# A change to a kernel

A Trainium2 kernel in raw Bass. Each change is traced through the code before it is run; then its result is given, and at the end why.

## The inputs

From the reference program:

~~~python
D_MODEL = 1024
BATCH = 1
SEQ = 1024
DEPTH = 1
MLA_HEADS = 8
MLA_NOPE = 64
MLA_ROPE = 32
MLA_V = 64
MLA_QK = MLA_NOPE + MLA_ROPE
MLA_Q_RANK = 256
MLA_KV_RANK = 128
RET_HEADS = 4
RET_DK = 64
RET_DV = 128
CHUNK = 128
Q_BLOCK = 128
D_FF = 4 * D_MODEL
ROPE_BASE = 10000.0
EPS = 1e-5
MLA_WIDTH = MLA_HEADS * MLA_V
RET_WIDTH = RET_HEADS * RET_DV
MIX_WIDTH = MLA_WIDTH + RET_WIDTH
ALPHA = (2.0 * DEPTH) ** 0.25
BETA = (8.0 * DEPTH) ** -0.25
IN_SPLITS = (MLA_Q_RANK, MLA_KV_RANK, MLA_ROPE,
             RET_HEADS * RET_DK, RET_HEADS * RET_DK, RET_WIDTH, RET_WIDTH)
IN_WIDTH = sum(IN_SPLITS)
IN_OFFSETS = tuple(int(v) for v in np.cumsum(IN_SPLITS)[:-1])
DEPTH_2 = 2
GRID_W = 64
CTX_LEN = 256
EPS_2 = 1e-6
A_WIDTH = D_MODEL // 2
A_CONV_W = 31
B_GROUPS = 4
B_WIDTH = D_MODEL // 2
B_GROUP_DIM = B_WIDTH // B_GROUPS
C_WIDTH = D_MODEL // 2
C_CONV_W = 3
HEAD_DIM = 64
N_Q_HEADS = (D_MODEL // 2) // HEAD_DIM
N_KV_HEADS = max(N_Q_HEADS // 4, 1)
WINDOW = 128
def setup_inputs(seed=0):
    out = dict(first_inputs(seed))
    for name, value in second_inputs(seed + 1).items():
        if name != "x":
            out[name + "_2"] = value
    return out
def setup_inputs(seed=0):
    import zlib
    import numpy as np
    out = dict(_drawn_inputs(seed))
    spreads = {}
    factors = {'ln_in_b': 2.671,
     'b_ada': 5.873,
     'mla_q_norm': 8.0,
     'w_uq': 7.744,
     'mla_kv_norm': 8.0,
     'ret_gn_g': 8.0,
     'ret_gn_b': 8.0,
     'ln1_b': 2.723,
     'ln2_b': 2.805,
     'ctx_2': 44.679,
     'c_ctx_2': 3.06,
     'e_norm_2': 8.0,
     'e_b_mod_2': 5.225,
     'e_a_conv_b_2': 8.0,
     'e_a_ln_g_2': 8.0,
     'e_a_ln_b_2': 8.0,
     'e_a_pw_b_2': 8.0,
     'o_norm_2': 7.707,
     'o_b_mod_2': 3.638,
     'o_sink_2': 8.0,
     'final_norm_2': 24.638}
    for name, (base, spread) in spreads.items():
        noise = np.random.default_rng([zlib.crc32(name.encode()), seed]).standard_normal(out[name].shape)
        drawn = base * np.exp(spread * noise) if base else spread * noise
        out[name] = __import__('jax').numpy.asarray(drawn.astype(out[name].dtype))
    for name, factor in factors.items():
        out[name] = (out[name] * factor).astype(out[name].dtype)
    return out
~~~

## The kernel

This version passes the check below. Parts that the changes do not touch are left out, as marked.

~~~python
from contextlib import ExitStack
import concourse.bass as bass
import numpy as np
from concourse import mybir
F32 = mybir.dt.float32
F32R = mybir.dt.float32r
BF16 = mybir.dt.bfloat16
I32 = mybir.dt.int32
ALU = mybir.AluOpType
ACT = mybir.ActivationFunctionType
AX = mybir.AxisListType
P = 128
D = 1024
KT = D // P
# ... lines 15 to 21 stand in the diff
N_Q, HEAD = 8, 64
GRID_W = 64
CONV_W = 31
PAD = CONV_W // 2
EPS_1, EPS_2 = 1e-5, 1e-6
ALPHA = 2.0 ** 0.25
IN_KR = 320
# ... lines 29 to 39 left out
VEC, _at = {}, 0
for _name, _n in VEC_PARTS:
    VEC[_name] = _at
    _at += _n
N_VEC = _at
def shape_constants():
# ... lines 46 to 93 left out
    for length in (SEQ, CTX):
        tiles = []
        for parity in range(2):
            for m in range(length // 2 // P):
                l = 2 * (m * P + np.arange(P)) + parity
                a = 2 * np.pi * (np.outer(l, np.arange(length // 2)) % length) / length
                tiles.append(np.concatenate([np.cos(a), np.sin(a)], 1))
        out[f"dft_{length}"] = np.concatenate(tiles).astype(np.float32)
    return out
def mask_constants():
    q, k = np.arange(P)[:, None], np.arange(P)[None, :]
    return np.concatenate([np.eye(P), np.where(k > q, NEG, 0.0), np.where(k < q, NEG, 0.0)], 1).astype(np.float32)
# ... lines 106 to 112 stand in the diff
        current = [0]
        def S(name):
            mine = named.setdefault(current[0], {})
            if name not in mine:
                mine[name] = banks_of_signals[current[0] % 2][len(mine)]
            return mine[name]
        def whole(name):
            return ctx.enter_context(nc.semaphore(name))
# ... lines 121 to 124 left out
        X = at("X", [P, KT, SEQ], F32, 0)
        RAW = [at(f"RAW{s}", [P, KT, P], F32, 32 * kb + 4 * kb * s) for s in range(2)]
        WH = [at(f"WH{s}", [P, KT, P], F32R, 40 * kb + 4 * kb * s) for s in range(2)]
        WL = [at(f"WL{s}", [P, KT, P], F32R, 48 * kb + 4 * kb * s) for s in range(2)]
        small = [56 * kb]
        def keep(name, shape, dt):
            n = int(np.prod(shape[1:])) * (2 if dt == BF16 else 4)
            t = at(name, shape, dt, small[0])
            small[0] += (n + 31) // 32 * 32
            return t
        IDENT = keep("IDENT", [P, P], F32)
        ONES = keep("ONES", [P, P], F32)
        MASKS = keep("MASKS", [P, 3 * P], BF16)
        V = keep("V", [P, N_VEC], F32)
        MODA = keep("MODA", [P, 48], F32)
        MODE = keep("MODE", [P, 24, 2], F32)
        MODO = keep("MODO", [P, 24, 2], F32)
        CACT = keep("CACT", [P, 8], F32)
        C2ACT = keep("C2ACT", [P, 8, 2], F32)
        GS = keep("GS", [P, 2, 8, 2], F32)
        KC = keep("KC", [P, CTX], F32)
        VC = keep("VC", [P, 2, P], F32)
        BNS = keep("BNS", [P, 8, 4, 6], F32)
        MV = keep("MV", [P, 32, 2], F32)
        SD = keep("SD", [P, 32], F32)
        RS = keep("RS", [P, 32], F32)
        assert small[0] <= 64 * kb, small[0]
        z0 = small[0]
        assert base + z0 + 144 * kb <= 229368, base + z0 + 144 * kb
        def Z(name, shape, dt, offset_kb):
            return at(name, shape, dt, z0 + int(offset_kb * kb))
        HH = Z("HH", [P, KT, SEQ], F32R, 80)
        HL = Z("HL", [P, KT, SEQ], F32R, 112)
        T32 = [Z(f"T32_{s}", [P, SEQ], F32, 72 + 4 * s) for s in range(2)]
        G = [ctx.enter_context(nc.psum_tensor(f"G{s}", [P, 1024], F32)) for s in range(2)]
        M = [ctx.enter_context(nc.psum_tensor(f"M{s}", [P, 1024], F32)) for s in range(2)]
        raw_loaded = [whole(f"raw_loaded{s}") for s in range(2)]
        raw_used = [whole(f"raw_used{s}") for s in range(2)]
        w_split = [whole(f"w_split{s}") for s in range(2)]
        unit_done = [whole(f"unit_done{s}") for s in range(2)]
        unit_freed = [whole(f"unit_freed{s}") for s in range(2)]
        left = {k: whole(f"stages_left_by_{k}") for k in ("act", "pe", "dve")}
        w_high = whole("w_high")
        split_begun = whole("split_begun")
        q_half = whole("q_half")
        moved = whole("moved")
        def vec(name, i=0, n=1):
            return V[:, VEC[name] + i:VEC[name] + i + n]
        stages = []
        count = {"raw": 0, "unit": 0, "dma": 0}
        def stage(name, progs, raw=None, units=0, dmas=(), per_unit=1):
            n_raw = sum(2 * n for n, _ in raw or [])
            stages.append(dict(name=name, progs=progs, raw=raw or [], r0=count["raw"], u0=count["unit"],
                               units=units, per_unit=per_unit, dmas=list(dmas), dma_end=count["dma"] + 16 * len(dmas)))
            count["raw"] += n_raw
            count["unit"] += units
            count["dma"] += 16 * len(dmas)
        def info(name):
            return next(s for s in stages if s["name"] == name)
        def cols(w, c0):
            return lambda s, i: w[:, bass.ds(c0 + i * 256 + s * P, P)].rearrange("(k p) n -> p k n", p=P)
        def load_unit(sp, r2, s, src, view):
            need(sp, raw_used[s], r2)
            sp.dma_start(view, src).then_inc(raw_loaded[s], 16)
        def split_unit(pool, s, r2, u2):
            pool.wait_ge(raw_loaded[s], r2 * 16 + 16)
            need(pool, unit_done[s], u2)
            pool.sem_inc(split_begun, 1)
            pool.tensor_scalar(WH[s][:], RAW[s][:], 1.0, 0.0, ALU.mult, ALU.add).then_inc(w_high, 1)
            pool.wait_ge(w_high, u2 * 2 + s + 1)
            need(pool, w_split[s], u2)
            pool.tensor_tensor(WL[s][:], RAW[s][:], WH[s][:].bitcast(F32), ALU.subtract).then_inc(w_split[s], 1)
            pool.wait_ge(w_split[s], u2 + 1)
            pool.sem_inc(raw_used[s], 1)
# ... lines 199 to 201 left out
        def gemm_unit(pe, s, u2, T, acts, order=range(KT), ready=None):
            hi, lo = acts
# ... lines 204 to 216 left out
        def lead_in(name, T, signal, tiles=range(KT), freed=None):
            def first_unit(pe):
                ready = {k: (S(signal), i + 1) for i, k in enumerate(tiles)}
                if freed:
                    pe.wait_ge(S(freed[0]), freed[1])
                gemm_unit(pe, 0, info(name)["u0"] // 2, T, (HH, HL),
                          [k for k in range(KT) if k not in ready] + list(tiles), ready)
            return first_unit
        def gemm_pairs(pe, u0, n_pairs, T, acts, after=None, led=False):
# ... lines 226 to 232 left out
        def turns(eng, n, body):
            body(0)
            if n > 1:
                with eng.Fori(1, n) as i:
                    body(i)
        def need(eng, signal, value):
            if not isinstance(value, int) or value > 0:
                eng.wait_ge(signal, value)
        def unit_ready(eng, U):
            eng.wait_ge(unit_done[U % 2], U // 2 + 1)
        MP = Z("MP", [P, KT, P], F32, 72)
        MS = [Z(f"MS{s}", [P, 2, P], F32, 76 + s) for s in range(2)]
        def mod_begin(dve):
            dve.sem_inc(S("mod_rows"), 1)
            for s in range(2):
                dve.sem_inc(S(f"mod_read{s}"), 1)
# ... lines 249 to 260 left out
        def mod_sum(pe, s, n, width):
            pe.wait_ge(S(f"mod_part{s}"), n + 1)
            pe.wait_ge(S(f"mod_read{s}"), n + 1)
            for c in range(width):
                m = pe.matmul(M[s][:, c:c + 1], MS[s][:, c, :], ONES[:, 0:1], start=True, stop=True)
            m.then_inc(S(f"mod_sum{s}"), 1)
        def mod_add(dve, s, n, dst, bias):
            dve.wait_ge(S(f"mod_sum{s}"), n + 1)
            dve.tensor_scalar(dst, M[s][:, 0:dst.shape[-1]], bias, None, ALU.add).then_inc(S(f"mod_read{s}"), 1)
# ... lines 270 to 285 left out
        def h_act(act, tag, ready, T, src, scale, shift, hh=None):
            for f in range(KT):
                act.wait_ge(ready, f + 1)
                if f >= 2:
                    act.wait_ge(S(tag + "_lo"), f - 1)
                act.activation(T32[f % 2][:, :T], src(f), ACT.Identity, bias=shift(f),
                               scale=scale(f)).then_inc(S(tag + "_t32"), 1)
                act.wait_ge(S(tag + "_t32"), f + 1)
                act.activation(HH[:, f, :T], T32[f % 2][:, :T], ACT.Copy).then_inc(S(tag + "_hi"), 1)
        def h_low(dve, tag, f, T):
            dve.wait_ge(S(tag + "_hi"), f + 1)
            dve.tensor_tensor(HL[:, f, :T], T32[f % 2][:, :T], HH[:, f, :T].bitcast(F32),
                              ALU.subtract).then_inc(S(tag + "_lo"), 1)
# ... lines 299 to 338 left out
            dve.tensor_tensor(MODA[:, 0:16], G[0][:, 0:16], vec("b_ada", 0, 16), ALU.add).then_inc(S("mod_in"), 1)
# ... lines 340 to 349 left out
            dve.tensor_tensor(MODA[:, 16:24], G[1][:, 0:8], vec("b_ada", 16, 8), ALU.add).then_inc(S("mod_in"), 1)
# ... lines 351 to 661 left out
        VH = [Z(f"VH{s}", [P, NT, MLA_V], F32, 48 + 2 * s) for s in range(2)]
# ... lines 663 to 667 left out
        SCALE_M = MLA_QK ** -0.5
        causal, before = MASKS[:, P:2 * P], MASKS[:, 2 * P:3 * P]
        identb = MASKS[:, 0:P]
        PARTS = [("q", 0), ("q", 1), ("swap", 0), ("k", 0), ("swap", 1), ("k", 1), ("v", 0)]
        N_PARTS = len(PARTS)
        PART = M[1][:, 512:1024]
        MNEG, MSUM, MRDEN, MMAX = [Z(n, [P, 2, NT], F32, 95.5 + 0.0625 * j)
# ... lines 675 to 836 left out
        def turn_stage(tag, att, tile0, gate=None, tmp=None):
# ... lines 838 to 859 left out
            def act_(act):
                for j in range(4):
                    act.wait_ge(S(tag + "_out"), j + 1)
                    act.activation(HH[:, tile0 + j, :], tmp[j % 2][:], ACT.Copy).then_inc(S(tag + "_hi"), 1)
# ... lines 864 to 869 left out
        NSQ = [Z(f"NSQ{s}", [P, SEQ], F32, 4 * s) for s in range(2)]
        NR = Z("NR", [P, SEQ], F32, 8)
        def out_stage(name, w, T, X_, gate, led, squares, first_ada=None):
            along = first_ada is not None
            def gather(dve, f):
                src = [NSQ[i % 2][:, :T] if squares else X_[:, i, :T] for i in range(KT)]
                if squares:
                    dve.wait_ge(S(name + "_sq"), f + 1)
                else:
                    U = info(name)["u0"] + f
# ... lines 880 to 886 left out
            def dve_(dve):
# ... lines 888 to 901 left out
            def act_(act):
                u0 = info(name)["u0"]
                for f in range(KT if squares else 0):
                    act.wait_ge(unit_freed[(u0 + f) % 2], (u0 + f) // 2 + 1)
                    if f >= 2:
                        act.wait_ge(S(name + "_acc"), max(f - 2, 1))
                    act.activation(NSQ[f % 2][:, :T], X_[:, f, :T], ACT.Square).then_inc(S(name + "_sq"), 1)
            def pe_(pe):
                gemm_pairs(pe, info(name)["u0"], 4, T, (HH, HL), led=True,
                           after=late_sum if along else None)
                if along:
                    mod_sum(pe, 1, 3, 1)
            def sp_(sp, r0):
                with_ada(sp, r0, KT, lambda j: w[:, j * P:(j + 1) * P].rearrange("(k p) n -> p k n", p=P), first_ada)
            progs = dict(lead=lead_in(name, T, *led), pe=pe_, dve=dve_, act=act_)
            if along:
# ... lines 918 to 925 stand in the diff
            for k in range(len(tiles)):
                if ready:
                    pe.wait_ge(ready, k + 1)
                for n in range(nt):
                    m = pe.matmul(dst[:, n * w:(n + 1) * w], ONES[:], tiles[k][:, n * w:(n + 1) * w],
                                  start=(k == 0), stop=(k == len(tiles) - 1))
# ... lines 932 to 934 left out
        def norm_stage(tag, X_, T, mean, eps, finish_dve, finish_act, n_tiles=KT, sq=NSQ, r=NR, gathered=False,
                       dmas=()):
            tiles = [X_[:, f, :T] for f in range(n_tiles)]
            width = n_tiles * P
            squares = mean or not gathered
            def pe_(pe):
                if mean:
                    ones_sum(pe, M[0], T, [r] if gathered else tiles).then_inc(S(tag + "_mean"), 1)
                if squares:
                    ones_sum(pe, M[1], T, [sq[k % 2] for k in range(n_tiles)], ready=S(tag + "_sq"),
                             used=S(tag + "_squ")).then_inc(S(tag + "_var"), 1)
                else:
                    ones_sum(pe, M[1], T, [r]).then_inc(S(tag + "_var"), 1)
            def dve_(dve):
                if mean:
                    dve.wait_ge(S(tag + "_mean"), 1)
                    for f in range(n_tiles):
                        dve.scalar_tensor_tensor(out=tiles[f], in0=M[0][:, :T], scalar=-1.0 / width, in1=tiles[f],
                                                 op0=ALU.mult, op1=ALU.add).then_inc(S(tag + "_c"), 1)
                dve.wait_ge(S(tag + "_sd"), 1)
                dve.reciprocal(r[:, :T], r[:, :T]).then_inc(S(tag + "_r"), 1)
                dve.wait_ge(S(tag + "_r"), 1)
                finish_dve(dve, tag, r)
            def act_(act):
                for f in range(n_tiles if squares else 0):
                    if mean:
                        act.wait_ge(S(tag + "_c"), f + 1)
                    if f >= 2:
                        act.wait_ge(S(tag + "_squ"), f - 1)
                    act.activation(sq[f % 2][:, :T], tiles[f], ACT.Square).then_inc(S(tag + "_sq"), 1)
                act.wait_ge(S(tag + "_var"), 1)
                act.activation(r[:, :T], M[1][:, :T], ACT.Sqrt, bias=vec(eps), scale=1.0 / width)\
# ... lines 967 to 1099 stand in the diff
            def dve_(dve, tag, r):
                for f in range(KT + 1):
                    if f < KT:
                        if f >= 2:
                            dve.wait_ge(S(tag + "_t32"), f - 1)
                        dve.tensor_tensor(XN[f % 2][:], X_[:, f, :T], r[:, :T], ALU.mult).then_inc(S(tag + "_xn"), 1)
                    if f:
                        h_low(dve, tag, f - 1, T)
            def act_(act, tag):
                h_act(act, tag, S(tag + "_xn"), T, lambda f: XN[f % 2][:], lambda f: GS[:, layer, f, c:c + 1],
                      lambda f: mod[:, f, c:c + 1])
# ... lines 1111 to 1114 left out
        def even_layer(tag, X_, T, c, r_known=None):
            rms_h(tag + "n", X_, T, 0, c, gathered=False, r_known=r_known)
            w = T + 2 * PAD
            U = Z(tag + "U", [P, 4, w], F32, 0)
            GA = Z(tag + "GA", [P, 4, T], F32, 17)
            VB = Z(tag + "VB", [P, 4, T], F32, 33)
            GB = Z(tag + "GB", [P, 4, T], F32, 49)
# ... lines 1122 to 1126 left out
            def conv(dve, a, b):
                for q in range(a, b):
                    j, k = divmod(q, CONV_W)
                    src, wk = U[:, j, k:k + T], V[:, VEC["conv_w"] + j * CONV_W + k:VEC["conv_w"] + j * CONV_W + k + 1]
# ... lines 1131 to 1182 left out
            FW = Z(tag + "FW", [P, 4, P], F32, 96)
            DFTD = Z(tag + "DFTD", [P, 256], F32, 98)
# ... lines 1185 to 1288 left out
            stage(fn, dict(act=fo_act, pe=fo_pe, dve=fo_dve, sp_free=fo_sp), raw=[(n_tok // 2, None)],
                  dmas=[(FW[:], A["e_b_fw"].rearrange("g d e -> d g e")), (DFTD[:], A["dft_d"])])
            def ln_dve(dve, t_, r):
                for j in range(4):
                    dve.tensor_tensor(U[:, j, 0:T], U[:, j, 0:T], r[:, :T], ALU.mult).then_inc(S(t_ + "_xn"), 1)
            def ln_act(act, t_):
                for j in range(4):
                    act.wait_ge(S(t_ + "_xn"), j + 1)
                    act.activation(U[:, j, 0:T], U[:, j, 0:T], ACT.Silu, bias=vec("a_ln_b", j),
                                   scale=vec("a_ln_g", j)).then_inc(S(t_ + "_s"), 1)
# ... lines 1299 to 1302 left out
            def pw_pe(pe):
                r0 = info(pn)["r0"]
# ... lines 1305 to 1313 left out
            def pw_dve(dve):
                r0 = info(pn)["r0"]
                for j in range(4):
                    dve.wait_ge(raw_used[j % 2], (r0 + j) // 2 + 1)
                    dve.scalar_tensor_tensor(out=GA[:, j, :], in0=G[j % 2][:, :T], scalar=vec("pw_b", j),
                                             in1=GA[:, j, :], op0=ALU.add, op1=ALU.mult).then_inc(S(pn + "_g"), 1)
                    dve.wait_ge(S(pn + "_hi"), j + 1)
                    dve.tensor_tensor(HL[:, j, :T], GA[:, j, :], HH[:, j, :T].bitcast(F32),
                                      ALU.subtract).then_inc(S(pn + "_lo"), 1)
            def pw_act(act):
                for j in range(4):
                    act.wait_ge(S(pn + "_g"), j + 1)
                    act.activation(HH[:, j, :T], GA[:, j, :], ACT.Copy).then_inc(S(pn + "_hi"), 1)
            def pw_sp(sp, r0):
                for j in range(4):
                    load_unit(sp, (r0 + j) // 2, j % 2,
                              A["e_a_pw_w"][:, j * P:(j + 1) * P].rearrange("(k p) n -> p k n", p=P),
                              RAW[j % 2][:, 0:4, :])
            stage(pn, dict(act=pw_act, pe=pw_pe, dve=pw_dve, sp_free=pw_sp), raw=[(2, None)])
            out_stage(tag + "out", A["e_w_out"], T, X_, lambda f: MODE[:, 16 + f, c:c + 1],
                      (pn + "_lo", range(4), (pn + "_g", 3)), squares=True)
# ... lines 1335 to 1341 stand in the diff
                for f in range(2 * q, 2 * q + 2):
                    for t in range(2):
                        m = pe.transpose(M[q % 2][:, 256 * (f % 2) + t * P:256 * (f % 2) + (t + 1) * P],
                                         CT[:, t, f * P:(f + 1) * P], IDENT[:])
                m.then_inc(S("cin_tr"), 1)
        def cin_dve(dve):
# ... lines 1348 to 1351 left out
        def cin_act(act):
            act.wait_ge(S("er_sum"), 1)
            act.activation(ER[:], G[0][:], ACT.Sqrt, bias=vec("eps2"), scale=1.0 / D).then_inc(S("er_sd"), 1)
# ... lines 1355 to 1378 left out
        SX = Z("SX", [P, 4, SEQ + 2], F32, 0)
        CB = Z("CB", [P, 4, SEQ], F32, 16.25)
        OQ = Z("OQ", [P, 4, SEQ], F32, 32.25)
        OK = Z("OK", [P, SEQ], F32, 48.25)
        OV = Z("OV", [P, SEQ], F32, 52.25)
# ... lines 1384 to 1389 left out
        def odd_act(act):
            u0 = info("odd")["u0"]
            for j in range(26):
                kind = odd_units[j][0]
# ... lines 1394 to 1451 left out
        WC, WS = Z("WC", [P, SEQ], F32, 96), Z("WS", [P, SEQ], F32, 100)
        OTMP = Z("OTMP", [P, SEQ], F32, 104)
        SWAPW = Z("SWAPW", [P, P], F32, 108)
# ... lines 1455 to 1484 left out
            def low(j):
                src, hi, lo = split_parts(j)
                dve.wait_ge(S("oj_hi"), j + 1)
                dve.tensor_tensor(lo, src, hi[:].bitcast(F32), ALU.subtract).then_inc(S("oj_lo"), 1)
# ... lines 1489 to 1536 left out
        WNEG, WSUM, WSINK, WRDEN = [Z(n, [P, 2, N_Q], F32, 106 + 0.0625 * i)
# ... lines 1538 to 1540 left out
        SCALE_W = HEAD ** -0.5
# ... lines 1542 to 1762 left out
        "ln1_g": tiles(g["ln1_g"]), "ln1_b": tiles(g["ln1_b"]), "ln2_g": tiles(g["ln2_g"]),
        "ln2_b": tiles(g["ln2_b"]), "e_norm": tiles(g["e_norm_2"]), "o_norm": tiles(g["o_norm_2"]),
        "b_ada": tiles(g["b_ada"]), "e_b": tiles(g["e_b_mod_2"]),
        "o_b": tiles(g["o_b_mod_2"]), "q_norm": tiles(g["mla_q_norm"]), "kv_norm": tiles(g["mla_kv_norm"]),
# ... lines 1767 to 1795 left out
~~~

## The check

Each version is built for the chip and then run in the instruction-level simulator with its race detector on. The run must end, and the outputs must be finite and agree with the reference within bounds. A version can fail by a data race, a semaphore race, a deadlock, NaN or inf, wrong values, a read of memory that it has not written, or a refusal by the build. The simulator fills memory that was never written with NaN and refuses most reads of bytes that still belong to an earlier tile.

## Change 1, to the kernel above

~~~diff
--- before.py
+++ after.py
@@ -15,7 +15,6 @@
 SEQ = 1024
 CTX = 256
 D_FF = 4096
-N_CHUNK = D_FF // D
 MLA_HEADS, NOPE, ROPE, MLA_V = 8, 64, 32, 64
 MLA_QK = NOPE + ROPE
 RET_HEADS, RET_DK = 4, 64
@@ -106,7 +105,7 @@
 def build_program(nc, A, out):
     ctx = ExitStack()
     with ctx:
-        BANK = 40
+        BANK = 56
         banks_of_signals = [[ctx.enter_context(nc.semaphore(f"stage_signal_{b}_{i}")) for i in range(BANK)]
                             for b in range(2)]
         named = {}
@@ -918,8 +917,6 @@
                 stage(name, dict(sp_free=sp_, **progs), raw=[(8, None)], units=8, per_unit=2)
             else:
                 stage(name, progs, raw=[(4, cols(w, 0))], units=8)
-        out_stage("wout", A["w_out"], SEQ, X, lambda f: MODA[:, 16 + f:17 + f],
-                  ("mturn_lo", range(4)), squares=False, first_ada=40)
         def ones_sum(pe, dst, T, tiles, ready=None, used=None):
             nt = max(1, T // 512)
             w = T // nt
@@ -967,133 +964,393 @@
                    .then_inc(S(tag + "_sd"), 1)
                 finish_act(act, tag)
             stage(tag, dict(act=act_, pe=pe_, dve=dve_), dmas=dmas)
+        def half(h):
+            return slice(512 * h, 512 * h + 512)
+        N_F = 5
+        FHT = [Z(f"FHT{i}", [P, SEQ], F32R, 4 * i) for i in range(N_F)]
+        FLT = [Z(f"FLT{i}", [P, SEQ], F32R, 20 + 4 * i) for i in range(N_F)]
+        T2 = [Z(f"T2_{s}", [P, SEQ], F32, 40 + 4 * s) for s in range(2)]
+        HSQ = [Z(f"HSQ{s}", [P, 512], F32, 48 + 2 * s) for s in range(2)]
+        HNR = [Z(f"HNR{s}", [P, 512], F32, 52 + 2 * s) for s in range(2)]
         ER = Z("ER", [P, SEQ], F32, 56)
-        def ln_finish(g, b, scale=None, shift=None):
-            def dve_(dve, tag, r):
-                for f in range(KT + 1):
-                    if f < KT:
-                        dve.scalar_tensor_tensor(out=X[:, f, :], in0=X[:, f, :], scalar=vec(g, f), in1=r[:],
-                                                 op0=ALU.mult, op1=ALU.mult).then_inc(S(tag + "_g"), 1)
-                    if f < KT and scale is not None:
-                        dve.wait_ge(S(tag + "_g"), f + 1)
-                        dve.tensor_scalar(X[:, f, :], X[:, f, :], vec(b, f), None, ALU.add).then_inc(S(tag + "_x"), 1)
-                    if f and scale is not None:
-                        h_low(dve, tag, f - 1, SEQ)
-                    if f and scale is None:
-                        dve.wait_ge(S(tag + "_xsq"), f)
-                        if f > 1:
-                            if f > 2:
-                                dve.wait_ge(S(tag + "_acc"), f - 2)
-                            dve.tensor_tensor(ER[:], NSQ[0][:] if f == 2 else ER[:], NSQ[(f - 1) % 2][:], ALU.add)\
-                               .then_inc(S(tag + "_acc"), 1)
-            def act_(act, tag):
-                if scale is not None:
-                    h_act(act, tag, S(tag + "_x"), SEQ, lambda f: X[:, f, :], scale, shift)
+        TN = [Z(f"TN{s}", [P, 512], F32, 60 + 2 * s) for s in range(2)]
+        HT = [Z(f"HT{s}", [P, 512], F32, 64 + 2 * s) for s in range(2)]
+        WMS = [Z(f"WMS{s}", [P, 2, P], F32, 68 + s) for s in range(2)]
+        RH = Z("RH", [P, 512], F32, 70)
+        CT = Z("CT", [P, 2, D], F32, 72)
+        ct_in = whole("ct_in")
+        N_C = D_FF // 512
+        LAST = N_C - 1
+        def ff_half(c):
+            return [x for n in range(2) for x in [("a", c, j, n) for j in range(4)] + [("b", c, f, n) for f in range(KT)]]
+        WF = [("o", 0, f, n) for n in range(2) for f in range(KT)] + ff_half(0)
+        for c in range(1, LAST):
+            WF += [("a", c, j, 2) for j in range(0 if c == 1 else 1, 4)]
+            if c + 1 < LAST:
+                WF.append(("a", c + 1, 0, 2))
+            WF += [("b", c, f, 2) for f in range(KT)]
+        WF += ff_half(LAST)
+        WF_AT = {u: i for i, u in enumerate(WF)}
+        A_AT = {u: i for i, u in enumerate([u for u in WF if u[0] == "a"])}
+        wf_mods = [("w_ada", "b_ada", MODA, 40 + j) for j in range(8)] + \
+            [("e_w_mod", "e_b", MODE, j) for j in range(24)] + [("o_w_mod", "o_b", MODO, j) for j in range(24)]
+        mod_behind, wf_loads, unit_load, mod_load = {}, [], {}, {}
+        for i, (kind, c, f, n) in enumerate(WF):
+            unit_load[i] = len(wf_loads)
+            wf_loads.append(("w", i))
+            if (kind == "o" and n == 0) or (n == 2 and (kind == "a" or f % 2)):
+                q = len(mod_load)
+                mod_behind[i], mod_load[q] = q, len(wf_loads)
+                wf_loads.append(("m", q))
+        assert len(mod_load) == len(wf_mods) and len(wf_loads) % 2 == 0 and len(WF) % 2 == 0
+        def wf_cols(n):
+            return slice(0, SEQ) if n == 2 else half(n)
+        def wf_U(i):
+            return info("wf")["u0"] + i
+        def wf_sp(sp, r0):
+            for what, i in wf_loads:
+                r = r0 + (unit_load if what == "w" else mod_load)[i]
+                if what == "m":
+                    w, _, _, j = wf_mods[i]
+                    src = A[w][:, j * P:(j + 1) * P]
+                    dst = RAW[r % 2][:]
+                else:
+                    kind, c, f, n = WF[i]
+                    src = {"o": lambda: A["w_out"][:, f * P:(f + 1) * P],
+                           "a": lambda: A["w_ff1"][:, c * 512 + f * P:c * 512 + (f + 1) * P],
+                           "b": lambda: A["w_ff2"][c * 512:(c + 1) * 512, f * P:(f + 1) * P]}[kind]()
+                    dst = RAW[r % 2][:, 0:4 if kind == "b" else 8, :]
+                load_unit(sp, r // 2, r % 2, src.rearrange("(k p) n -> p k n", p=P), dst)
+        def wf_pool(pool):
+            r0 = info("wf")["r0"]
+            for i, (kind, c, f, n) in enumerate(WF):
+                r, U = r0 + unit_load[i], wf_U(i)
+                k = 4 if kind == "b" else 8
+                raw, hi, lo = RAW[r % 2][:, 0:k, :], WH[U % 2][:, 0:k, :], WL[U % 2][:, 0:k, :]
+                pool.wait_ge(raw_loaded[r % 2], (r // 2) * 16 + 16)
+                need(pool, unit_done[U % 2], U // 2)
+                pool.tensor_scalar(hi, raw, 1.0, 0.0, ALU.mult, ALU.add).then_inc(w_high, 1)
+                pool.wait_ge(w_high, U + 1)
+                need(pool, w_split[U % 2], U // 2)
+                pool.tensor_tensor(lo, raw, hi.bitcast(F32), ALU.subtract).then_inc(w_split[U % 2], 1)
+                pool.wait_ge(w_split[U % 2], U // 2 + 1)
+                pool.sem_inc(raw_used[r % 2], 1)
+        def wf_unit(pe, i):
+            kind, c, f, n = WF[i]
+            U, s = wf_U(i), wf_U(i) % 2
+            pe.wait_ge(w_split[s], U // 2 + 1)
+            need(pe, unit_freed[s], U // 2)
+            order = list(range(4 if kind == "b" else KT))
+            if i == 0:
+                order = order[4:] + order[:4]
+            if kind == "a" and c == 0 and f == 0:
+                pe.wait_ge(S("l1_lo"), KT * (n + 1))
+            for j, k in enumerate(order):
+                if i == 0 and k < 4:
+                    pe.wait_ge(S("mturn_lo"), k + 1)
+                if kind == "b":
+                    pe.wait_ge(S("ff_lo"), A_AT["a", c, k, n] + 1)
+                    hi, lo = FHT[(4 * c + k) % N_F], FLT[(4 * c + k) % N_F]
+                else:
+                    hi, lo = HH[:, k, :], HL[:, k, :]
+                for part, moving in ((WH, hi), (WH, lo), (WL, hi)):
+                    for h in ((0, 1) if n == 2 else (n,)):
+                        m = pe.matmul(G[s][:, half(h)], part[s][:, k, :], moving[:, half(h)],
+                                      start=(j == 0 and part is WH and moving is hi),
+                                      stop=(j == len(order) - 1 and part is WL))
+            m.then_inc(unit_done[s], 1)
+        def wf_lead(pe):
+            wf_unit(pe, 0)
+        def norm_mean_pe(pe, tag, h):
+            pe.wait_ge(S(tag + "_acc"), 7 * h + 7)
+            pe.matmul(M[0][:, half(h)], ONES[:], HNR[h][:], start=True, stop=True).then_inc(S(tag + "_mean"), 1)
+        def norm_var_pe(pe, tag, h):
+            for f in range(KT):
+                pe.wait_ge(S(tag + "_sq"), KT * h + f + 1)
+                pe.matmul(M[1][:, half(h)], ONES[:], HSQ[f % 2][:], start=(f == 0), stop=(f == KT - 1))\
+                  .then_inc(S(tag + "_squ"), 1)
+        MOD_COL = 1020
+        def wf_mod_sum(pe, q):
+            width = 1 if q < 8 else 2
+            pe.wait_ge(S("mod_part"), q + 1)
+            if q >= 2:
+                pe.wait_ge(S("mod_read"), q - 1)
+            for x in range(width):
+                m = pe.matmul(M[q % 2][:, MOD_COL + x:MOD_COL + x + 1], WMS[q % 2][:, x, :], ONES[:, 0:1],
+                              start=True, stop=True)
+            m.then_inc(S("mod_sum"), 1)
+        def wf_pe(pe):
+            after = {("o", 0, 0, 1): lambda: norm_mean_pe(pe, "l1", 0), ("o", 0, 2, 1): lambda: norm_var_pe(pe, "l1", 0),
+                     ("a", 0, 0, 0): lambda: norm_mean_pe(pe, "l1", 1), ("a", 0, 2, 0): lambda: norm_var_pe(pe, "l1", 1),
+                     ("a", LAST, 0, 1): lambda: norm_mean_pe(pe, "l2", 0),
+                     ("a", LAST, 3, 1): lambda: norm_var_pe(pe, "l2", 0)}
+            for i, u in enumerate(WF):
+                if i:
+                    wf_unit(pe, i)
+                if i in mod_behind:
+                    wf_mod_sum(pe, mod_behind[i])
+                if u in after:
+                    after[u]()
+            norm_mean_pe(pe, "l2", 1)
+            norm_var_pe(pe, "l2", 1)
+        GSL, BSL = keep("GSL", [P, 8], F32), keep("BSL", [P, 8], F32)
+        def wf_act(act):
+            for t in range(2):
+                act.dma_start(CT[:, t, :], A["ctx"][t * P:(t + 1) * P, :]).then_inc(ct_in, 16)
+            def squares(tag, h):
+                for f in range(KT):
+                    g = KT * h + f
+                    act.wait_ge(S(tag + "_c"), g + 1)
+                    if g >= 2:
+                        act.wait_ge(S(tag + "_squ"), g - 1)
+                    act.activation(HSQ[f % 2][:], X[:, f, half(h)], ACT.Square).then_inc(S(tag + "_sq"), 1)
+            def root(tag, h):
+                act.wait_ge(S(tag + "_squ"), KT * h + KT)
+                if h:
+                    act.wait_ge(S(tag + "_xn"), KT)
+                act.activation(RH[:], M[1][:, half(h)], ACT.Sqrt, bias=vec("eps1"), scale=1.0 / D)\
+                   .then_inc(S(tag + "_sd"), 1)
+            def first_finish(h):
+                act.wait_ge(S("l1_gs"), 3)
+                for f in range(KT):
+                    g = KT * h + f
+                    act.wait_ge(S("l1_xn"), g + 1)
+                    if g >= 2:
+                        act.wait_ge(S("l1_lo"), g - 1)
+                    act.activation(HT[f % 2][:], TN[f % 2][:], ACT.Identity, bias=BSL[:, f:f + 1], scale=GSL[:, f:f + 1])\
+                       .then_inc(S("l1_t32"), 1)
+                    act.wait_ge(S("l1_t32"), g + 1)
+                    act.activation(HH[:, f, half(h)], HT[f % 2][:], ACT.Copy).then_inc(S("l1_hi"), 1)
+                    act.activation(X[:, f, half(h)], TN[f % 2][:], ACT.Identity, bias=vec("ln1_b", f),
+                                   scale=vec("ln1_g", f)).then_inc(S("l1_x"), 1)
+            def second_finish(h):
+                for f in range(KT):
+                    g = KT * h + f
+                    act.wait_ge(S("l2_xn"), g + 1)
+                    act.activation(X[:, f, half(h)], TN[f % 2][:], ACT.Identity, bias=vec("ln2_b", f),
+                                   scale=vec("ln2_g", f)).then_inc(S("l2_x"), 1)
+                    act.wait_ge(S("l2_x"), g + 1)
+                    if f >= 2:
+                        act.wait_ge(S("l2_er"), 7 * h + max(f - 2, 1))
+                    elif h:
+                        act.wait_ge(S("l2_er"), 6 + f)
+                    act.activation(HT[f % 2][:], X[:, f, half(h)], ACT.Square).then_inc(S("l2_xsq"), 1)
+            def feed(u):
+                i, a = WF_AT[u], A_AT[u]
+                _, c, j, n = u
+                U, s, t, cc = wf_U(i), wf_U(i) % 2, T2[a % 2], wf_cols(n)
+                unit_ready(act, U)
+                if a >= 2:
+                    act.wait_ge(S("ff_lo"), a - 1)
+                act.activation(t[:, cc], G[s][:, cc], ACT.Relu).then_inc(unit_freed[s], 1)
+                act.wait_ge(unit_freed[s], U // 2 + 1)
+                act.activation(t[:, cc], t[:, cc], ACT.Square).then_inc(S("ff_sq"), 1)
+                act.wait_ge(S("ff_sq"), a + 1)
+                act.activation(FHT[(4 * c + j) % N_F][:, cc], t[:, cc], ACT.Copy).then_inc(S("ff_hi"), 1)
+            squares("l1", 0)
+            root("l1", 0)
+            first_finish(0)
+            feed(("a", 0, 0, 0))
+            squares("l1", 1)
+            feed(("a", 0, 1, 0))
+            feed(("a", 0, 2, 0))
+            root("l1", 1)
+            feed(("a", 0, 3, 0))
+            first_finish(1)
+            for u in A_AT:
+                if u[1] in range(1, LAST) or u[1] == 0 and u[3] == 1 or u[1] == LAST and u[3] == 0:
+                    feed(u)
+            feed(("a", LAST, 0, 1))
+            squares("l2", 0)
+            for j in range(1, 4):
+                feed(("a", LAST, j, 1))
+            root("l2", 0)
+            second_finish(0)
+            squares("l2", 1)
+            root("l2", 1)
+            second_finish(1)
+        def wf_dve(dve):
+            rows_done = [0]
+            def mod_rows_of(q):
+                r = info("wf")["r0"] + mod_load[q]
+                xs = [CACT[:]] if q < 8 else [C2ACT[:, :, 0], C2ACT[:, :, 1]]
+                dve.wait_ge(raw_loaded[r % 2], (r // 2) * 16 + 16)
+                if q >= 2:
+                    dve.wait_ge(S("mod_sum"), q - 1)
+                for k in range(KT):
+                    for x, v in enumerate(xs):
+                        acc = WMS[q % 2][:, x, :]
+                        if k == 0:
+                            dve.tensor_scalar(acc, RAW[r % 2][:, 0, :], v[:, 0:1], None, ALU.mult)\
+                               .then_inc(S("mod_row"), 1)
+                        else:
+                            dve.wait_ge(S("mod_row"), rows_done[0] + 1 - len(xs))
+                            dve.scalar_tensor_tensor(out=acc, in0=RAW[r % 2][:, k, :], scalar=v[:, k:k + 1], in1=acc,
+                                                     op0=ALU.mult, op1=ALU.add).then_inc(S("mod_row"), 1)
+                        rows_done[0] += 1
+                dve.wait_ge(S("mod_row"), rows_done[0])
+                dve.sem_inc(raw_used[r % 2], 1)
+                dve.sem_inc(S("mod_part"), 1)
+            def mod_add_of(q):
+                _, bias, dst, j = wf_mods[q]
+                dve.wait_ge(S("mod_sum"), q + 1)
+                if q < 8:
+                    dve.tensor_scalar(dst[:, j:j + 1], M[q % 2][:, MOD_COL:MOD_COL + 1], vec(bias, j), None, ALU.add)\
+                       .then_inc(S("mod_read"), 1)
+                else:
+                    dve.tensor_scalar(dst[:, j, :], M[q % 2][:, MOD_COL:MOD_COL + 2], vec(bias, j), None, ALU.add)\
+                       .then_inc(S("mod_read"), 1)
+            def freed(u):
+                U = wf_U(WF_AT[u])
+                dve.wait_ge(unit_freed[U % 2], U // 2 + 1)
+            def evict(u, gate, behind=None):
+                _, c, f, n = u
+                U, cc = wf_U(WF_AT[u]), wf_cols(n)
+                unit_ready(dve, U)
+                if behind:
+                    freed(behind)
+                if u[0] == "b" and c == 0:
+                    dve.wait_ge(S("l1_x"), KT * n + f + 1)
+                if u[0] == "b":
+                    dve.wait_ge(S("mod_read"), 8)
+                dve.scalar_tensor_tensor(out=X[:, f, cc], in0=G[U % 2][:, cc], scalar=gate, in1=X[:, f, cc],
+                                         op0=ALU.mult, op1=ALU.add).then_inc(unit_freed[U % 2], 1)
+            def evict_out(f, n):
+                evict(("o", 0, f, n), MODA[:, 16 + f:17 + f])
+            b_units = [u for u in WF if u[0] == "b"]
+            def evict_ff(u):
+                k = b_units.index(u)
+                evict(u, MODA[:, 40 + u[2]:41 + u[2]], b_units[k - 1] if k else None)
+            def feed_low(u):
+                _, c, j, n = u
+                a, cc, k = A_AT[u], wf_cols(n), (4 * c + j) % N_F
+                dve.wait_ge(S("ff_hi"), a + 1)
+                dve.tensor_tensor(FLT[k][:, cc], T2[a % 2][:, cc], FHT[k][:, cc].bitcast(F32), ALU.subtract)\
+                   .then_inc(S("ff_lo"), 1)
+            def gather(tag, last, f, h):
+                if f == 0:
                     return
+                freed(last(f, h))
+                if f > 1:
+                    dve.wait_ge(S(tag + "_acc"), 7 * h + f - 1)
+                dve.tensor_tensor(HNR[h][:], X[:, 0, half(h)] if f == 1 else HNR[h][:], X[:, f, half(h)], ALU.add)\
+                   .then_inc(S(tag + "_acc"), 1)
+            def gather_out(f, h):
+                gather("l1", lambda f, h: ("o", 0, f, h), f, h)
+            def gather_ff(f, h):
+                gather("l2", lambda f, h: ("b", LAST, f, h), f, h)
+            def center(tag, h):
+                dve.wait_ge(S(tag + "_mean"), h + 1)
                 for f in range(KT):
-                    act.wait_ge(S(tag + "_g"), f + 1)
-                    act.activation(X[:, f, :], X[:, f, :], ACT.Identity, bias=vec(b, f), scale=1.0)\
-                       .then_inc(S(tag + "_x"), 1)
-                    act.wait_ge(S(tag + "_x"), f + 1)
-                    if f >= 2:
-                        act.wait_ge(S(tag + "_acc"), max(f - 2, 1))
-                    act.activation(NSQ[f % 2][:], X[:, f, :], ACT.Square).then_inc(S(tag + "_xsq"), 1)
-            return dve_, act_
-        norm_stage("ln1", X, SEQ, True, "eps1", *ln_finish("ln1_g", "ln1_b", lambda f: MODA[:, 32 + f:33 + f],
-                                                           lambda f: MODA[:, 24 + f:25 + f]), gathered=True)
-        FH = Z("FH", [P, KT, SEQ], F32R, 0)
-        FL = Z("FL", [P, KT, SEQ], F32R, 32)
-        T2 = [Z(f"T2_{s}", [P, SEQ], F32, 64 + 4 * s) for s in range(2)]
-        PER_CHUNK = 3 * KT // N_CHUNK
-        def ff_mod(q):
-            if q >= 2 * PER_CHUNK:
-                return None
-            return (("e_w_mod", "e_b", MODE) if q < PER_CHUNK else ("o_w_mod", "o_b", MODO)) + (q % PER_CHUNK,)
-        def ff_r2(c, q):
-            return c * (8 + PER_CHUNK) + (info("ff")["r0"] // 2 + min(q // 2, PER_CHUNK) + q // 2)
-        def ff_mod_rows(dve, c, q):
-            if ff_mod(q):
-                mod_rows(dve, q % 2, ff_r2(c, q) + 1, c * (4 * PER_CHUNK) + 2 * q, [C2ACT[:, :, 0], C2ACT[:, :, 1]])
-        def ff_mod_sum(pe, c, q):
-            if ff_mod(q):
-                mod_sum(pe, q % 2, c * PER_CHUNK + q // 2, 2)
-        def ff_mod_add(dve, c, q):
-            if ff_mod(q):
-                _, bias, dst, j = ff_mod(q)
-                mod_add(dve, q % 2, c * PER_CHUNK + q // 2,
-                        dst[:, bass.ds(c * PER_CHUNK + j, 1), :].rearrange("p a b -> p (a b)"),
-                        V[:, bass.ds(c * PER_CHUNK + (VEC[bias] + j), 1)])
-        def ff_pool(pool):
-            u0 = info("ff")["u0"]
-            def chunk(c):
-                for q in range(2 * KT):
-                    split_unit(pool, q % 2, ff_r2(c, q), c * 8 + (u0 // 2 + q // 2))
-            turns(pool, N_CHUNK, chunk)
-        def ff_pe(pe):
-            u0 = info("ff")["u0"]
-            def chunk(c):
-                for q in range(2 * KT):
-                    ready = {k: (S("ff_lo"), c * 8 + (k + 2)) for k in range(KT)} if q == KT else None
-                    if q or not isinstance(c, int):
-                        gemm_unit(pe, q % 2, c * 8 + (u0 // 2 + q // 2), SEQ, (FH, FL) if q >= KT else (HH, HL),
-                                  ready=ready)
-                    if q:
-                        ff_mod_sum(pe, c, q - 1)
-            turns(pe, N_CHUNK, chunk)
-        def ff_act(act):
-            u0 = info("ff")["u0"]
-            with act.Fori(0, N_CHUNK) as c:
-                for j in range(KT):
-                    s = j % 2
-                    act.wait_ge(unit_done[s], c * 8 + (u0 // 2 + j // 2 + 1))
-                    act.wait_ge(S("ff_lo"), c * 8 + (max(j - 1, 0) + 1))
-                    act.activation(T2[s][:], G[s][:], ACT.Relu).then_inc(unit_freed[s], 1)
-                    act.wait_ge(unit_freed[s], c * 8 + (u0 // 2 + j // 2 + 1))
-                    act.activation(T2[s][:], T2[s][:], ACT.Square).then_inc(S("ff_sq"), 1)
-                    act.wait_ge(S("ff_sq"), c * 8 + (j + 1))
-                    act.activation(FH[:, j, :], T2[s][:], ACT.Copy).then_inc(S("ff_hi"), 1)
-        def ff_dve(dve):
-            u0 = info("ff")["u0"]
-            dve.sem_inc(S("ff_lo"), 1)
-            mod_begin(dve)
-            with dve.Fori(0, N_CHUNK) as c:
-                for j in range(KT):
-                    ff_mod_rows(dve, c, j)
-                    dve.wait_ge(S("ff_hi"), c * 8 + (j + 1))
-                    dve.tensor_tensor(FL[:, j, :], T2[j % 2][:], FH[:, j, :].bitcast(F32),
-                                      ALU.subtract).then_inc(S("ff_lo"), 1)
-                    if j:
-                        ff_mod_add(dve, c, j - 1)
-                for f in range(KT):
-                    s = f % 2
-                    ff_mod_rows(dve, c, KT + f)
-                    dve.wait_ge(unit_done[s], c * 8 + (u0 // 2 + 4 + f // 2 + 1))
-                    dve.wait_ge(unit_freed[s], c * 8 + (u0 // 2 + 4 + f // 2))
-                    dve.scalar_tensor_tensor(out=X[:, f, :], in0=G[s][:], scalar=MODA[:, 40 + f:41 + f],
-                                             in1=X[:, f, :], op0=ALU.mult, op1=ALU.add).then_inc(unit_freed[s], 1)
-                    ff_mod_add(dve, c, KT + f - 1)
-            for s in range(2):
-                dve.wait_ge(S(f"mod_read{s}"), N_CHUNK * PER_CHUNK + 1)
+                    dve.scalar_tensor_tensor(out=X[:, f, half(h)], in0=M[0][:, half(h)], scalar=-1.0 / D,
+                                             in1=X[:, f, half(h)], op0=ALU.mult, op1=ALU.add).then_inc(S(tag + "_c"), 1)
+            def inverse(tag, h):
+                dve.wait_ge(S(tag + "_sd"), h + 1)
+                dve.reciprocal(RH[:], RH[:]).then_inc(S(tag + "_r"), 1)
+                dve.wait_ge(S(tag + "_r"), h + 1)
+            def scaled(tag, f, h):
+                g = KT * h + f
+                if g >= 2:
+                    dve.wait_ge(S(tag + "_x"), g - 1)
+                dve.wait_ge(S(tag + "_c"), g + 1)
+                dve.tensor_tensor(TN[f % 2][:], X[:, f, half(h)], RH[:], ALU.mult).then_inc(S(tag + "_xn"), 1)
+            def low(f, h):
+                dve.wait_ge(S("l1_hi"), KT * h + f + 1)
+                dve.tensor_tensor(HL[:, f, half(h)], HT[f % 2][:], HH[:, f, half(h)].bitcast(F32), ALU.subtract)\
+                   .then_inc(S("l1_lo"), 1)
+            def rms_add(f, h):
+                if f == 0:
+                    return
+                dve.wait_ge(S("l2_xsq"), KT * h + f + 1)
+                if f > 1:
+                    dve.wait_ge(S("l2_er"), 7 * h + f - 1)
+                dve.tensor_tensor(ER[:, half(h)], HT[0][:] if f == 1 else ER[:, half(h)], HT[f % 2][:], ALU.add)\
+                   .then_inc(S("l2_er"), 1)
+            dve.tensor_tensor(GSL[:], vec("ln1_g", 0, 8), MODA[:, 32:40], ALU.mult).then_inc(S("l1_gs"), 1)
+            dve.tensor_tensor(BSL[:], vec("ln1_b", 0, 8), MODA[:, 32:40], ALU.mult).then_inc(S("l1_gs"), 1)
+            dve.wait_ge(S("l1_gs"), 2)
+            dve.tensor_tensor(BSL[:], BSL[:], MODA[:, 24:32], ALU.add).then_inc(S("l1_gs"), 1)
+            for f in range(KT):
+                mod_rows_of(f)
+                evict_out(f, 0)
+                if f:
+                    mod_add_of(f - 1)
+                    gather_out(f - 1, 0)
+            gather_out(KT - 1, 0)
+            mod_add_of(7)
+            evict_out(0, 1)
+            center("l1", 0)
+            for f in (1, 2):
+                evict_out(f, 1)
+                gather_out(f, 1)
+            inverse("l1", 0)
+            scaled("l1", 0, 0)
+            for f in range(1, KT):
+                scaled("l1", f, 0)
+                low(f - 1, 0)
+                if f in (1, 3, 5, 7):
+                    evict_out(3 + f // 2, 1)
+                    gather_out(3 + f // 2, 1)
+            low(KT - 1, 0)
+            evict_out(7, 1)
+            gather_out(7, 1)
+            feed_low(("a", 0, 0, 0))
+            center("l1", 1)
+            for j in (1, 2):
+                feed_low(("a", 0, j, 0))
+            inverse("l1", 1)
+            feed_low(("a", 0, 3, 0))
+            scaled("l1", 0, 1)
+            for f in range(1, KT):
+                scaled("l1", f, 1)
+                low(f - 1, 1)
+                evict_ff(("b", 0, f - 1, 0))
+            low(KT - 1, 1)
+            evict_ff(("b", 0, KT - 1, 0))
+            next_q = [8]
+            for i in range(WF_AT["a", 0, 0, 1], len(WF)):
+                u = WF[i]
+                if u == ("a", LAST, 0, 1):
+                    break
+                if next_q[0] in mod_load and i + 1 in mod_behind and mod_behind[i + 1] == next_q[0]:
+                    if next_q[0] > 8:
+                        mod_add_of(next_q[0] - 1)
+                    mod_rows_of(next_q[0])
+                    next_q[0] += 1
+                feed_low(u) if u[0] == "a" else evict_ff(u)
+                if u == ("b", LAST - 1, KT - 1, 2):
+                    mod_add_of(next_q[0] - 1)
+                if u[0] == "b" and u[1] == LAST and u[2] >= 1:
+                    gather_ff(u[2] - 1, 0)
+            gather_ff(KT - 1, 0)
+            feed_low(("a", LAST, 0, 1))
+            center("l2", 0)
+            for j in range(1, 4):
+                feed_low(("a", LAST, j, 1))
+            inverse("l2", 0)
+            scaled("l2", 0, 0)
+            for f in range(1, KT):
+                scaled("l2", f, 0)
+                rms_add(f - 1, 0)
+                evict_ff(("b", LAST, f - 1, 1))
+                gather_ff(f - 1, 1)
+            rms_add(KT - 1, 0)
+            evict_ff(("b", LAST, KT - 1, 1))
+            gather_ff(KT - 1, 1)
+            center("l2", 1)
+            dve.wait_ge(S("mod_read"), len(wf_mods))
             for l, (mod, gain) in enumerate(((MODE, "e_norm"), (MODO, "o_norm"))):
                 for c in range(2):
                     dve.scalar_tensor_tensor(out=GS[:, l, :, c], in0=mod[:, 8:16, c], scalar=1.0,
                                              in1=vec(gain, 0, 8), op0=ALU.add, op1=ALU.mult).then_inc(S("gs"), 1)
-        def ff_sp(sp, r0):
-            with sp.Fori(0, N_CHUNK) as c:
-                for q in range(2 * KT):
-                    s, f = q % 2, q % KT
-                    src = A["w_ff1"][:, bass.ds(c * D + f * P, P)] if q < KT else \
-                        A["w_ff2"][bass.ds(c * D, D), f * P:(f + 1) * P]
-                    load_unit(sp, ff_r2(c, q), s, src.rearrange("(k p) n -> p k n", p=P), RAW[s][:])
-                    if ff_mod(q):
-                        w, _, _, j = ff_mod(q)
-                        load_unit(sp, ff_r2(c, q) + 1, s, A[w][:, bass.ds(c * (PER_CHUNK * P) + j * P, P)]
-                                  .rearrange("(k p) n -> p k n", p=P), RAW[s][:])
-        stage("ff", dict(lead=lead_in("ff", SEQ, "ln1_lo"), act=ff_act, pe=ff_pe, dve=ff_dve, sp_free=ff_sp, pool=ff_pool),
-              raw=[((8 + PER_CHUNK) * N_CHUNK, None)], units=16 * N_CHUNK)
-        CT = Z("CT", [P, 2, D], F32, 44)
-        norm_stage("ln2", X, SEQ, True, "eps1", *ln_finish("ln2_g", "ln2_b"),
-                   dmas=[(CT[:, t, :], A["ctx"][t * P:(t + 1) * P, :]) for t in range(2)])
+            inverse("l2", 1)
+            scaled("l2", 0, 1)
+            for f in range(1, KT):
+                scaled("l2", f, 1)
+                rms_add(f - 1, 1)
+            rms_add(KT - 1, 1)
+        stage("wf", dict(lead=wf_lead, act=wf_act, pe=wf_pe, dve=wf_dve, sp_free=wf_sp, pool=wf_pool),
+              raw=[(len(wf_loads) // 2, None)], units=len(WF))
         def rms_h(tag, X_, T, layer, c, gathered=True, r_known=None):
             mod = (MODE, MODO)[layer]
             XN = [Z(f"XN{tag}{s}", [P, T], F32, 12 + 4 * s) for s in range(2)]
@@ -1335,7 +1592,7 @@
         XC = Z("XC", [P, KT, CTX], F32, 22)
         def cin_pe(pe):
             ones_sum(pe, G[0], SEQ, [ER]).then_inc(S("er_sum"), 1)
-            pe.wait_ge(moved, info("ln2")["dma_end"])
+            pe.wait_ge(ct_in, 32)
             for q in range(4):
                 if q >= 2:
                     pe.wait_ge(S("cin_x"), q - 1)
~~~

### Trace

1. The hunks in order.
- `N_CHUNK` goes.
- `BANK` goes from 40 to 56, giving 112 stage semaphores.
- The separate `wout` call goes.
- `ln_finish`, `ln1`, the `ff` stage and `ln2` go.
- One stage `wf` replaces them. It adds FHT/FLT (5 slots each), T2, HSQ, HNR, TN, HT, WMS, RH, CT (moved to 72 KB) and semaphore `ct_in`. `GSL, BSL` come from `keep`. It adds programs for sp, pool, pe, act and dve.
- `cin_pe` waits on `ct_in` ≥ 32.

2. Z layout in KB: FHT 0–20, FLT 20–40, T2 40–48, HSQ 48–52, HNR 52–56, ER 56–60, TN 60–64, HT 64–68, WMS 68–70, RH 70–72, CT 72–80, HH 80–112, HL 112–144. The Z tiles touch but do not overlap, and they end at 144, the figure in the passing assertion.

3. Signals: about 33 names are used in `wf` (l1_*, l2_*, ff_*, mod_*, gs), fewer than 56. The 112 stage semaphores plus those created by `whole` are under the 256 on the core, of which some are reserved, as far as printed.

4. Unit and load counts. WF = 16 + 24 + (13 + 4·12 + 11) + 24 = 136, which is even. The modulations behind units are 8 from w_out, then 9 (c=1), 32 (c=2..5) and 7 (c=6), total 56. `wf_mods` is 8+24+24 = 56. Loads are 136+56 = 192, even. The assertion holds.

5. Can the raw slots stall? `load_unit` for r waits `raw_used[r%2]` ≥ r//2. Each r is released once, by Pool for a weight or by DVE for a modulation. Load r+2 cannot precede release r, so the shared counter has no ambiguous increment. For q=8, DVE takes the rows before evicting b(0,7,1), and PE sums them after a(1,0,2). The load needs only earlier releases. No cycle.

6. `wf_pool` drops `sem_inc(split_begun, 1)`. Is anyone counting on it? No printed line waits on `split_begun`; the possible waiters are left out, so nothing is decided here.

7. First half of norm l1. PE runs `norm_mean_pe("l1", 0)` after o(0,1) and waits for acc 7, which `gather_out(7, 0)` supplies. DVE then evicts o(0,1) and centers. ACT squares, and PE takes the variances after o(2,1). `evict_out(1,1)` and `(2,1)` precede `inverse`, so PE is not starved of a freed G. `first_finish(0)` writes HH columns 0:512 while PE reads only 512:1024 for the n=1 units.

8. Second half. `squares("l1",1)` at g=10 waits squ ≥ 9, produced by PE after a(0,2,0). That unit needs G freed from a(0,0,0), and ACT's `feed(("a", 0, 0, 0))` ran before the squares. PE therefore reaches var(1). ACT then feeds 1 and 2 and takes the root; DVE does `feed_low` 1 and 2 and then `inverse`. The orders match, with no deadlock.

9. FHT ring. a(c+1,0) uses slot (4c+4)%5, the one free of chunk c. a(c+1,1) returns to slot 4c%5, and PE issues it after all of b(c,*); ACT waits for its `unit_done`. Middle trip c=3: slots 2,3,4,0, with a(4,0) in 1. Last: c=6 has 4,0,1,2 and a(7,0) has 3. T2 reuse waits `ff_lo` ≥ a−1. Clean.

10. PSUM. The modulation sum writes column 1020 of M[q%2], in the tensor's second bank. l1 mean/var of half 0 use the first bank. Half 1 uses the second bank, but it is reached only after acc 14, later on DVE than `mod_add_of(7)`, and q=8 follows l1_lo 16, after the root's read. q waits `mod_read` ≥ q−1, which covers q−2's read. No accumulation group is open across a modulation sum: each `norm_var_pe` runs its eight matmuls without one in between.

11. CT at 72 KB is filled by two ACT DMAs, +32 on `ct_in`, and read after `ct_in` ≥ 32. No wf buffer uses 72–80. Entry ordering against the previous stage lies in left-out lines.

12. Where do `GSL, BSL = keep(...)` land? `keep` places at `small[0]` and advances it. `z0 = small[0]` was frozen earlier, and `Z` uses `z0 + offset`. No printed `keep` lies between. GSL therefore occupies z0..z0+32 bytes and BSL z0+32..z0+64. `FHT[0]` is `Z("FHT0", [P, SEQ], F32R, 0)`, starting at z0. GSL is FHT[0] columns 0:8 and BSL is columns 8:16.

13. Are the lifetimes disjoint? DVE writes GSL and BSL at the start, `l1_gs` reaches 3, and `first_finish(0)` reads them correctly. Next comes `feed(("a", 0, 0, 0))`: c=0, j=0, slot 0, cc = 0:512, and the Copy writes `FHT[0][:, 0:512]`, covering both vectors. Then `first_finish(1)` runs ACT `Identity, bias=BSL[:, f:f + 1], scale=GSL[:, f:f + 1]` for f=0..7. Nothing rewrites GSL or BSL in between, and the `l1_gs` wait is already met. Scale and bias are thus relu² values of tokens 0..15.

14. Would this show as a race? ACT's Copy gives ff_hi 1, DVE's `feed_low` waits on it, and DVE's later `center("l1", 1)` gives l1_c 9, on which ACT waits in `squares`. The overwrite is therefore ordered before the second read. The first reads are ordered before it through l1_t32 and the `low` chain. The initial DVE write is ordered by l1_gs. No unordered pair exists, and the bytes were written, so they are not NaN.

15. Effect: HH and HL for tokens 512..1023 carry a wrong modulated normalization in every channel. All eight FFN chunks consume them, and X of that half goes wrong before ln2. The magnitudes stay finite in fp32, and ln2 normalizes them again. The later layers mix tokens, so the error spreads far beyond any rounding bound.

16. Remaining: the l2 tail. `rms_add` waits `l2_xsq` 8h+f+1, and ACT reuses HT after `l2_er` 7h+max(f−2,1), or 6+f for the first tiles of half 1. At h=1, f=0 it needs er 6, the add of f=6 that last read HT[0]; f=1 needs 7. Correct.

17. Weighing: the schedule and the counts close. The certain fault is the overlap of `keep` tiles made after `z0` with FHT[0]; it is deterministic and ordered. The forecast is finite but wrong outputs. The residual doubt is the left-out `split_begun` waiters and the body of `at`.

Verdict before the run: it gives wrong values (chance of passing: 5 in 100).

### Result

The version read memory that it had not written, or went out of bounds.

~~~text
RuntimeError: Attempt to read data for sbuf tensor BSL_171 (id: 128) accessed memory that's potentially conflicting with
  - FHT0_145 (line 123, 
~~~

## Trying a fix

Steps 12 and 13 found it: BSL_171 in the message is the `BSL` that shares bytes with FHT0_145, `FHT[0]`. The message is cut after line 123. Both late `keep` tiles must be reserved before `z0` is taken; the Z area itself has no gap.

~~~diff
--- before.py
+++ after.py
@@ -148,4 +148,5 @@
         SD = keep("SD", [P, 32], F32)
         RS = keep("RS", [P, 32], F32)
+        GSL, BSL = keep("GSL", [P, 8], F32), keep("BSL", [P, 8], F32)
         assert small[0] <= 64 * kb, small[0]
         z0 = small[0]
@@ -1094,5 +1095,4 @@
             norm_mean_pe(pe, "l2", 1)
             norm_var_pe(pe, "l2", 1)
-        GSL, BSL = keep("GSL", [P, 8], F32), keep("BSL", [P, 8], F32)
         def wf_act(act):
             for t in range(2):
~~~

Both vectors now lie below `z0`, so no Z tile can cover them before `first_finish(1)` reads them. `z0` rises by 64 bytes, which keeps 32-byte alignment but must still pass both space assertions; `N_VEC` and `base` are not printed, though room is likely. The first error may hide a later one, chiefly a left-out waiter on `split_begun` or an entry ordering. The patch should pass unless such a fault exists. Chance of passing: 80 in 100.

The patched version deadlocked.

~~~text
DeadlockException: Deadlock detected!
simulate(): machine quiescent with 46 timeline(s) still parked — deadlock:
  core 0 I-16058: parked on DeviceAcquire { device: Engine { engine: PE, component: WAIT_STAGE }, role: OTHER, parts: DeviceParts { mask: 65535, mode: 0 } }
  core 0 I-16058: parked on SemWait { wait: SyncWait { sync_type: semaphore, id: 221, ant_name: Some("unit_freed1"), wait_mode: sem_ge_imm, wait_value: Some(71), wait_reg: None }, receive_overhead_ns: 29 }
  core 0 I-16059: parked on DeviceAcquire { device: Engine { engine: PE, component: WAIT_STAGE }, role: OTHER, parts: DeviceParts { mask: 65535, mode: 0 } }
  core 0 I-16060: parked on DeviceAcquire { device: Engine { engine: PE, component: WAIT_STAGE }, role: OTHER, parts: DeviceParts { mask: 65535, mode: 0 } }
[cut]
~~~

### A second try, on top of the first

The overlap is gone; the run now reaches a deadlock that it hid. PE waits for `unit_freed1` at 71. In `wf_unit` that is U = 143, likely index 127, ("a", LAST, 3, 1), if the stage starts at unit 16. The printed order closes a cycle there. That unit needs the G of ("a", LAST, 1, 1), which ACT frees only in the `feed` after `squares("l2", 0)`. The squares stop at f = 2, which waits for `l2_squ` 1; PE gives it in `norm_var_pe("l2", 0)`, queued behind ("a", LAST, 3, 1). The diff's `after` entry sets this off. The variance must come one unit earlier, as l1 does after ("a", 0, 2, 0). Moving ACT's feed instead would also delay the squares. The message is cut after three instructions.

~~~diff
--- before.py
+++ after.py
@@ -1085,5 +1085,5 @@
                      ("a", 0, 0, 0): lambda: norm_mean_pe(pe, "l1", 1), ("a", 0, 2, 0): lambda: norm_var_pe(pe, "l1", 1),
                      ("a", LAST, 0, 1): lambda: norm_mean_pe(pe, "l2", 0),
-                     ("a", LAST, 3, 1): lambda: norm_var_pe(pe, "l2", 0)}
+                     ("a", LAST, 2, 1): lambda: norm_var_pe(pe, "l2", 0)}
             for i, u in enumerate(WF):
                 if i:
~~~

Unit ("a", LAST, 2, 1) needs only the G that ACT freed in `feed(("a", LAST, 0, 1))`, before the squares. PE then takes the variance, ACT finishes the squares and feeds 1 to 3, and PE goes on. DVE centers before `feed_low` of 1, so no new cycle appears. No count or space changes. What remains is a left-out waiter on `split_begun` or a later reader that the deadlock hid; this makes a pass likely, not certain. Chance of passing: 77 in 100.

The patched version passed the check.

The run confirms the deadlock's cure and, with the first patch kept, a pass of the simulator check; the patched version was not run on a chip. Both patches cure their faults and keep the change whole. "must be reserved before `z0`" is too strong: ER's bytes, unwritten until the l2 adds, would also do. Unit 16 and a waiter on `split_begun` were guesses about left-out lines; no such waiter stopped this run.

## Why change 1 failed

The rule for the first fault comes from the code: `Z` counts from the `z0` that was fixed earlier, so a `keep` after it hands out bytes that Z tiles also hold. The check refuses most reads of bytes that still belong to another tile. Before the change, every printed `keep` stood above `z0`. By the code's order a chip would be harmed too: it would use squared activations as scale and bias.

The rule for the second: an engine may queue the work that gives a signal behind a unit only if the slot that the unit waits for is freed without that signal. Before the change, `norm_stage` was a stage of its own, with no such units between its sums.

The trace in hindsight. Steps 12 and 13 found the real overlap and, by the code's order, the read that was refused; the printed part of the message names the two tensors but no instruction. Step 14 holds: the accesses are ordered and the bytes are not NaN. The false inference is in step 17, that this leaves "finite but wrong outputs", and the verdict rests on it. The check's own text says that the simulator refuses most reads of bytes that still belong to an earlier tile, so the refusal could be forecast before any comparison of values.

Step 15 is false where it carries the wrong values through ln2 into the later layers: without the second patch the program hangs in the first l2 variance. Step 17's "the schedule and the counts close" is also false. Steps 7 and 8 traced l1, and step 16 took up the l2 tail, but no step traced the first l2 variance against the G slots. The run after the first patch showed that hang, and the patched version, with the variance one unit earlier, passed.

To carry over. When a change allocates from a bump pointer after a second region's base was taken from it, compute both addresses, and class a read of the other tensor's bytes by the check's ownership rule before its values. When statistics are interleaved with double-buffered units, trace each norm's waits separately against the slots that the units queued ahead of its sums need.
